# A change to a kernel

A Trainium2 kernel in Tile for eight cores. Each change is traced through the code before it is run; then its result is given, and at the end why.

## The inputs

From the reference program:

~~~python
D_MODEL = 1024
BATCH = 1
SEQ = 1024
DEPTH = 2
CHUNK = 64
N_META = 16
N_PAD = CHUNK - N_META
N_MIXERS = 2
RMS_EPS = 1e-6
L2_EPS = 1e-6
GDN_QK_HEADS = 8
GDN_V_HEADS = 16
GDN_HEAD_DIM = 128
GDN_CONV = 4
GDN_KEY_DIM = GDN_QK_HEADS * GDN_HEAD_DIM
GDN_VAL_DIM = GDN_V_HEADS * GDN_HEAD_DIM
GDN_QKV_DIM = 2 * GDN_KEY_DIM + GDN_VAL_DIM
GDN_IN = GDN_QKV_DIM + GDN_VAL_DIM + 2 * GDN_V_HEADS
ML_HEADS = 4
ML_QK_DIM = 128
ML_V_DIM = 256
ML_GATE_CAP = 15.0
ML_QK_TOT = ML_HEADS * ML_QK_DIM
ML_V_TOT = ML_HEADS * ML_V_DIM
ML_IN = 2 * ML_QK_TOT + 2 * ML_V_TOT + 2 * ML_HEADS
FFN_DIM = 2816
FFN_CONV = 3
N_GDN_LAYERS = (DEPTH + 1) // 2
N_ML_LAYERS = DEPTH // 2
kernel_name = "hybrid_gdn_mlstm_convffn_trunk"
_drawn_inputs = setup_float32
def setup_float32(seed: int = 0) -> dict:
    key = jax.random.key(0)
    ks = jax.random.split(key, 20)
    f32 = jnp.float32
    nrm = lambda k, shape, s: jax.random.normal(k, shape, f32) * s
    x = nrm(ks[0], (BATCH, SEQ, D_MODEL), 1.0)
    meta_tokens = nrm(ks[1], (N_META, D_MODEL), 1.0)
    norm_w = 1.0 + nrm(ks[2], (DEPTH, 4, D_MODEL), 0.05)
    gdn_w_in = nrm(ks[3], (N_GDN_LAYERS, D_MODEL, GDN_IN), D_MODEL ** -0.5)
    gdn_conv_w = nrm(ks[4], (N_GDN_LAYERS, GDN_CONV, GDN_QKV_DIM), GDN_CONV ** -0.5)
    gdn_a_log = jnp.log(jax.random.uniform(ks[5], (N_GDN_LAYERS, GDN_V_HEADS), f32, 1.0, 16.0))
    dt = jnp.exp(jax.random.uniform(ks[6], (N_GDN_LAYERS, GDN_V_HEADS), f32, np.log(1e-3), np.log(1e-1)))
    gdn_dt_bias = dt + jnp.log(-jnp.expm1(-dt))
    gdn_norm_w = 1.0 + nrm(ks[7], (N_GDN_LAYERS, GDN_HEAD_DIM), 0.05)
    gdn_w_out = nrm(ks[8], (N_GDN_LAYERS, GDN_VAL_DIM, D_MODEL), GDN_VAL_DIM ** -0.5)
    ml_w_in = nrm(ks[9], (N_ML_LAYERS, D_MODEL, ML_IN), D_MODEL ** -0.5)
    ig_b = nrm(ks[10], (N_ML_LAYERS, ML_HEADS), 0.1)
    fg_b = jnp.linspace(3.0, 6.0, ML_HEADS, dtype=f32)[None] + nrm(ks[11], (N_ML_LAYERS, ML_HEADS), 0.1)
    ml_gate_b = jnp.concatenate([ig_b, fg_b], -1)
    ml_norm_w = 1.0 + nrm(ks[12], (N_ML_LAYERS, ML_V_TOT), 0.05)
    ml_w_out = nrm(ks[13], (N_ML_LAYERS, ML_V_TOT, D_MODEL), ML_V_TOT ** -0.5)
    ffn_w_up = nrm(ks[14], (DEPTH, D_MODEL, 2 * FFN_DIM), D_MODEL ** -0.5)
    ffn_conv_w = nrm(ks[15], (DEPTH, FFN_CONV, 2 * FFN_DIM), FFN_CONV ** -0.5)
    ffn_conv_b = nrm(ks[16], (DEPTH, 2 * FFN_DIM), 0.01)
    ffn_w_down = nrm(ks[17], (DEPTH, FFN_DIM, D_MODEL), FFN_DIM ** -0.5)
    return {"x": x, "meta_tokens": meta_tokens, "norm_w": norm_w,
            "gdn_w_in": gdn_w_in, "gdn_conv_w": gdn_conv_w, "gdn_a_log": gdn_a_log,
            "gdn_dt_bias": gdn_dt_bias, "gdn_norm_w": gdn_norm_w, "gdn_w_out": gdn_w_out,
            "ml_w_in": ml_w_in, "ml_gate_b": ml_gate_b, "ml_norm_w": ml_norm_w, "ml_w_out": ml_w_out,
            "ffn_w_up": ffn_w_up, "ffn_conv_w": ffn_conv_w, "ffn_conv_b": ffn_conv_b, "ffn_w_down": ffn_w_down}
def setup_float32(seed=0):
    import zlib
    import numpy as np
    out = dict(_drawn_inputs(seed))
    spreads = {}
    factors = {'ffn_conv_b': 4.202}
    for name, (base, spread) in spreads.items():
        noise = np.random.default_rng([zlib.crc32(name.encode()), seed]).standard_normal(out[name].shape)
        drawn = base * np.exp(spread * noise) if base else spread * noise
        out[name] = __import__('jax').numpy.asarray(drawn.astype(out[name].dtype))
    for name, factor in factors.items():
        out[name] = (out[name] * factor).astype(out[name].dtype)
    return out
def setup_inputs():
    return {k: jnp.asarray(v).astype(jnp.bfloat16) for k, v in setup_float32(0).items()}
~~~

## The kernel

This version passes the check below. Parts that the changes do not touch are left out, as marked.

~~~python
import math
import concourse.bass as bass
from concourse import mybir
F32 = mybir.dt.float32
BF = mybir.dt.bfloat16
AF = mybir.ActivationFunctionType
OP = mybir.AluOpType
D = 1024
NM = 16
EPS = 1e-6
HALF = 512
FF = 352
def input_shard_spec():
    return {}
def kernel(tc, ins, outs):
    nc = tc.nc
    out = outs[0]
    G = [list(range(8))]
    pid = nc.partition_id()
    V, S, P, T, Q = nc.vector, nc.scalar, nc.gpsimd, nc.tensor, nc.sync
    from contextlib import ExitStack
    es = ExitStack()
    cst = es.enter_context(tc.sbuf_pool(name="cst", bufs=1))
    wp = es.enter_context(tc.sbuf_pool(name="wp", bufs=1))
    res = es.enter_context(tc.sbuf_pool(name="res", bufs=1))
    psm = es.enter_context(tc.psum_pool(name="psm", bufs=1))
    pin_ins = [None]
    last_silu = [None]
    last_lnexp = [None]
    def nosync(a, b):
        tc.add_manual_dep(a.ins, b.ins.name, mybir.DependencyInfo(mybir.DependencyClass.NoSync, mybir.DependencyReason.DATA), reason="act table order")
    def pin():
        i = S.preload_act_table_set("natural_log_exp_and_others")
        if last_silu[0] is not None:
            nosync(i, last_silu[0])
        pin_ins[0] = i
    def act(o, i, f, **kw):
        r = S.activation(o, i, f, **kw)
        if f == AF.Silu:
            if last_lnexp[0] is not None:
                nosync(r, last_lnexp[0])
            last_silu[0] = r
        elif f in (AF.Ln, AF.Exp):
            if pin_ins[0] is not None:
                nosync(r, pin_ins[0])
            last_lnexp[0] = r
        return r
    def mm_ps(dt=F32, n=512):
        return psm.tile([128, n], dt, name="mm", tag="mm", bufs=5)
    def sm_ps():
        return psm.tile([128, 512], F32, name="sm", tag="sm", bufs=1)
    def acc_ps(i):
        return psm.tile([128, 512], F32, name=f"acc{i}", tag=f"acc{i}", bufs=1)
    x2 = ins["x"][0]
    xpool = ExitStack()
    xp = xpool.enter_context(tc.sbuf_pool(name="xp", bufs=1, side="right"))
    xt = []
    for t in range(8):
        a = xp.tile([128, D], BF, name=f"xt{t}", tag="xt", bufs=4)
        Q.dma_start(out=a[:], in_=x2[128 * t:128 * (t + 1), :])
        xt.append(a)
        if t == 0:
            xm = xp.tile([16, D], BF, name="xm")
            Q.dma_start(out=xm[:], in_=ins["meta_tokens"][:, :])
            nwr = xp.tile([64, 128], BF, name="nwr")
            Q.dma_start(out=nwr[:], in_=ins["norm_w"].rearrange("i n (k p) -> (i n k) p", p=128))
    win = xp.tile([128, 8, 772], BF, name="win")
    gw = ins["gdn_w_in"][0]
    def wsl(ap2, c0, n):
        return ap2[:, bass.ds(c0, n)].rearrange("(k p) c -> p k c", p=128)
    Q.dma_start(out=win[:, :, 0:128], in_=wsl(gw, pid * 128, 128))
    Q.dma_start(out=win[:, :, 128:256], in_=wsl(gw, pid * 128 + 1024, 128))
    gall = xp.tile([128, 8, 32], BF, name="gall")
    Q.dma_start(out=gall[:], in_=gw[:, 6144:6176].rearrange("(k p) c -> p k c", p=128))
    cwr = xp.tile([4, 512], BF, name="cwr")
    cw = ins["gdn_conv_w"][0]
    Q.dma_start(out=cwr[:, 0:128], in_=cw[:, bass.ds(pid * 128, 128)])
    Q.dma_start(out=cwr[:, 128:256], in_=cw[:, bass.ds(pid * 128 + 1024, 128)])
    Q.dma_start(out=cwr[:, 256:512], in_=cw[:, bass.ds(pid * 256 + 2048, 256)])
    alb = xp.tile([128, 16], BF, name="alb")
    dtb = xp.tile([128, 16], BF, name="dtb")
    Q.dma_start(out=alb[:], in_=ins["gdn_a_log"][0].partition_broadcast(128))
    Q.dma_start(out=dtb[:], in_=ins["gdn_dt_bias"][0].partition_broadcast(128))
    Q.dma_start(out=win[:, :, 256:512], in_=wsl(gw, pid * 256 + 2048, 256))
    Q.dma_start(out=win[:, :, 512:768], in_=wsl(gw, pid * 256 + 4096, 256))
    gnr = xp.tile([2, 128], BF, name="gnr")
    Q.dma_start(out=gnr[0:1, :], in_=ins["gdn_norm_w"][0:1, :])
    Q.dma_start(out=gnr[1:2, :], in_=ins["ml_norm_w"][0:1, bass.ds(pid * 128, 128)])
    xo = xp.tile([128, D], BF, name="xo")
    Q.dma_start(out=xo[0:64, :], in_=x2[bass.ds(pid * 64, 64), :])
    Q.dma_start(out=xo[64:128, :], in_=x2[bass.ds(pid * 64 + 512, 64), :])
    mo = xp.tile([2, D], BF, name="mo")
    Q.dma_start(out=mo[:], in_=ins["meta_tokens"][bass.ds(pid * 2, 2), :])
    fr = []
    for i in range(2):
        a = xp.tile([4, 704], BF, name=f"fr{i}")
        for u in range(2):
            Q.dma_start(out=a[0:3, u * FF:(u + 1) * FF], in_=ins["ffn_conv_w"][i][:, bass.ds(pid * FF + u * 2816, FF)])
            Q.dma_start(out=a[3:4, u * FF:(u + 1) * FF], in_=ins["ffn_conv_b"][i:i + 1, bass.ds(pid * FF + u * 2816, FF)])
        fr.append(a)
    wout = wp.tile([128, 16, D], BF, name="wout", tag="wout")
    wo = ins["gdn_w_out"][0].rearrange("(k p) d -> p k d", p=128)
    for i in range(4):
        Q.dma_start(out=wout[:, 4 * i:4 * i + 4, :], in_=wo[:, 4 * i:4 * i + 4, :])
    def load_up(i):
        w = wp.tile([128, 8, 704], BF, name=f"wup{i}", tag="wup")
        u = ins["ffn_w_up"][i]
        Q.dma_start(out=w[:, :, 0:FF], in_=wsl(u, pid * FF, FF))
        Q.dma_start(out=w[:, :, FF:704], in_=wsl(u, pid * FF + 2816, FF))
        return w
    JS = [(0, 128), (128, 128), (256, 96)]
    def load_down(i):
        w = wlate.tile([128, 3, 8, D], BF, name=f"wd{i}", tag="wd")
        u = ins["ffn_w_down"][i].rearrange("(s c) d -> c s d", c=FF)
        for j, (c0, n) in enumerate(JS):
            for h in range(2):
                Q.dma_start(out=w[0:n, j, 4 * h:4 * h + 4, :], in_=u[c0:c0 + n, 4 * h:4 * h + 4, :])
        return w
    wup0 = load_up(0)
    mlw = ins["ml_w_in"][0]
    hd = pid // 2
    mall = cst.tile([128, 8, 8], BF, name="mall")
    Q.dma_start(out=mall[:], in_=mlw[:, 3072:3080].rearrange("(k p) c -> p k c", p=128))
    mgb = cst.tile([128, 8], BF, name="mgb")
    Q.dma_start(out=mgb[:], in_=ins["ml_gate_b"][0].partition_broadcast(128))
    pin()
    ident = cst.tile([128, 128], BF, name="ident")
    identf = cst.tile([128, 128], F32, name="identf")
    triU = cst.tile([128, 128], F32, name="triU")
    strL = cst.tile([128, 128], F32, name="strL")
    strLb = cst.tile([128, 128], BF, name="strLb")
    triUb = cst.tile([128, 128], BF, name="triUb")
    blk = cst.tile([128, 4, 32], BF, name="blk")
    lmc = cst.tile([128, 5, 32], BF, name="lmc")
    x2m = cst.tile([128, 32], BF, name="x2m")
    mneg = cst.tile([128, 4, 128], BF, name="mneg")
    mnegf = cst.tile([128, 128], F32, name="mnegf")
    ones = cst.tile([128, 128], BF, name="ones")
    onesf = cst.tile([128, 128], F32, name="onesf")
    vmask = cst.tile([128, 9], F32, name="vmask")
    eps_t = cst.tile([128, 1], F32, name="eps_t")
    qsc_t = cst.tile([128, 1], F32, name="qsc_t")
# ... lines 143 to 145 left out
    V.memset(qsc_t[:], -0.5 * math.log(128.0))
    def sel(ap, pattern, base, cm, op, fill):
        P.affine_select(out=ap, in_=ap, compare_op=op, fill=fill, base=base, pattern=pattern, channel_multiplier=cm)
    for t_ in (ident, identf):
        V.memset(t_[:], 0.0)
# ... lines 151 to 162 left out
    for s in (1, 2, 4, 8, 16, 32, 64):
        m = cst.tile([128, 128], BF, name=f"lm{s}")
# ... lines 165 to 181 left out
    nwc = cst.tile([128, 64], F32, name="nwc")
# ... lines 183 to 185 left out
    colw = cst.tile([128, 18], F32, name="colw")
# ... lines 187 to 193 left out
    for i in range(2):
        c = cst.tile([128, 6, 4], F32, name=f"fcw{i}")
# ... lines 196 to 204 left out
    def nw(i, n, k):
        return nwc[:, (i * 4 + n) * 8 + k:(i * 4 + n) * 8 + k + 1]
    P.tensor_copy(win[:, :, 768:770], gall[:, :, bass.ds(pid * 2, 2)])
    P.tensor_copy(win[:, :, 770:772], gall[:, :, bass.ds(pid * 2 + 16, 2)])
    for k in range(8):
        V.tensor_scalar(out=win[:, k, :], in0=win[:, k, :], scalar1=nw(0, 0, k), scalar2=None, op0=OP.mult)
    gbt = cst.tile([128, 2], F32, name="gbt")
    def prep_ml():
        Q.dma_start(out=mwin[:, :, 0:128], in_=wsl(mlw, hd * 128, 128))
        Q.dma_start(out=mwin[:, :, 128:256], in_=wsl(mlw, hd * 128 + 512, 128))
        Q.dma_start(out=mwin[:, :, 256:384], in_=wsl(mlw, pid * 128 + 1024, 128))
        Q.dma_start(out=mwin[:, :, 384:512], in_=wsl(mlw, pid * 128 + 2048, 128))
        P.tensor_copy(wmg[:, :, 0:1], mall[:, :, bass.ds(hd, 1)])
        P.tensor_copy(wmg[:, :, 1:2], mall[:, :, bass.ds(hd + 4, 1)])
        P.tensor_copy(gbt[:, 0:1], mgb[:, bass.ds(hd, 1)])
        P.tensor_copy(gbt[:, 1:2], mgb[:, bass.ds(hd + 4, 1)])
        for k in range(8):
            V.tensor_scalar(out=mwin[:, k, :], in0=mwin[:, k, :], scalar1=nw(1, 0, k), scalar2=None, op0=OP.mult)
            V.tensor_scalar(out=wmg[:, k, :], in0=wmg[:, k, :], scalar1=nw(1, 0, k), scalar2=None, op0=OP.mult)
    def fold_up(w, i):
        for k in range(8):
            V.tensor_scalar(out=w[:, k, :], in0=w[:, k, :], scalar1=nw(i, 2, k), scalar2=None, op0=OP.mult)
    def rsqrt_act(dst, src, n_mean, bias2=0.0, tmp=None):
        p = src.shape[0]
        tmp = src if tmp is None else tmp
        act(tmp, src, AF.Ln, bias=eps_t[0:p, :], scale=1.0 / n_mean)
        act(dst, tmp, AF.Exp, bias=bias2, scale=-0.5)
    gp = ExitStack()
    g1 = gp.enter_context(tc.sbuf_pool(name="g1", bufs=1))
    hT = xp.tile([128, 8, 1040], BF, name="hT")
    ssx = cst.tile([128, 9], F32, name="ssx")
    rsx = cst.tile([128, 9], F32, name="rsx")
    V.memset(ssx[:], 1.0)
    tlist = [(xm, 16, 0)] + [(xt[t], 128, t + 1) for t in range(8)]
    for grp in ([0, 1, 2], [3, 4], [5, 6], [7, 8]):
        for ti in grp:
            a, p, c = tlist[ti]
            junk = xp.tile([128, D], BF, name="junk", tag="junk", bufs=1)
# ... lines 243 to 248 left out
        for ti in grp:
            a, p, c = tlist[ti]
            xn = xp.tile([128, D], BF, name="xn", tag="xn", bufs=2)
            V.tensor_scalar(out=xn[0:p, :], in0=a[0:p, :], scalar1=rsx[0:p, c:c + 1], scalar2=None, op0=OP.mult)
            ps = mm_ps(BF, 1024)
            pv = ps[:].rearrange("p (k t) -> p k t", k=8)
# ... lines 255 to 261 left out
    NA, NB = 66, 64
    hsA = res.tile([128, 8, NA], F32, name="hsA")
    hsB = res.tile([128, 8, NB], F32, name="hsB")
    def load_res():
        for kk in range(1):
            ps = mm_ps(BF, 1024)
            pv = ps[:].rearrange("p (k t) -> p k t", k=8)
            for k in range(8):
                T.transpose(pv[:, k, :], xo[:, 128 * k:128 * k + 128], ident[:])
            V.tensor_copy(hsA[:, :, 0:64], pv[:, :, 0:64])
            V.tensor_copy(hsB[:], pv[:, :, 64:128])
            ps = mm_ps(BF, 1024)
            pv = ps[:, 0:16].rearrange("p (k t) -> p k t", k=8)
            for k in range(8):
                T.transpose(pv[:, k, :], mo[:, 128 * k:128 * k + 128], ident[0:2, 0:2])
            V.tensor_copy(hsA[:, :, 64:66], pv[:, :, :])
    GRP = [(0, 16), (16, 512), (528, 512)]
    def proj_mm(ps, c0, M, col, n):
        for k in range(8):
            T.matmul(ps[0:M, 0:n], win[:, k, c0:c0 + M], hT[:, k, col:col + n], start=(k == 0), stop=(k == 7))
    dg = xp.tile([128, 16, 128], BF, name="dg")
    for i in range(16):
        V.tensor_scalar(out=dg[:, i, :], in0=ident[:], scalar1=colw[:, i:i + 1], scalar2=None, op0=OP.mult)
    kq = g1.tile([128, 9, 2, 128], BF, name="kq")
    vT = g1.tile([128, 9, 2, 128], BF, name="vT")
    V.memset(kq[:, 0, :, :], 0.0)
    V.memset(vT[:, 0, :, :], 0.0)
    zs = g1.tile([128, 2, 1040], BF, name="zs")
    raws = []
    for ct in range(4):
        raws.append(None)
    def grid(t, sl, gi):
        if gi == 0:
            return t[:, 0, sl, 0:16]
        return t[:, 1 + 4 * (gi - 1):5 + 4 * (gi - 1), sl, :]
    sil = xp.tile([128, 2, 1040], BF, name="sil")
    for ct in (1, 0, 2, 3):
        raws[ct] = xp.tile([128, 1043], BF, name="raw", tag="raw", bufs=2)
# ... lines 300 to 322 left out
    gsb = g1.tile([128, 9, 4], F32, name="gsb")
# ... lines 324 to 327 left out
    for ct in (1, 0):
        for gi, (c0, n) in enumerate(GRP):
            sq = g1.tile([128, 512], BF, name="sq", tag="sq", bufs=2)
# ... lines 331 to 333 left out
            rb = g1.tile([128, 512], BF, name="rb", tag="rb", bufs=2)
# ... lines 335 to 341 left out
    beta = g1.tile([128, 9, 2], F32, name="beta")
    nbeta = g1.tile([128, 9, 2], F32, name="nbeta")
    gcol = g1.tile([128, 9, 2], F32, name="gcol")
    gt1 = g1.tile([128, 9, 2], F32, name="gt1")
    gt2 = g1.tile([128, 9, 2], F32, name="gt2")
    alv = g1.tile([128, 2], F32, name="alv")
    dtv = g1.tile([128, 2], F32, name="dtv")
# ... lines 349 to 351 left out
    act(gt1[:], gsb[:, :, 0:2], AF.Exp, scale=-1.0)
    V.tensor_scalar(out=gt1[:], in0=gt1[:], scalar1=1.0, scalar2=None, op0=OP.add)
    V.reciprocal(beta[:], gt1[:])
    V.tensor_scalar(out=nbeta[:], in0=beta[:], scalar1=-1.0, scalar2=None, op0=OP.mult)
    bc9 = lambda a: a[:].unsqueeze(1).to_broadcast([128, 9, 2])
    V.tensor_tensor(out=gt1[:], in0=gsb[:, :, 2:4], in1=bc9(dtv), op=OP.add)
    act(gt2[:], gt1[:], AF.Abs)
    act(gt2[:], gt2[:], AF.Exp, scale=-1.0)
    act(gt2[:], gt2[:], AF.Ln, bias=1.0)
    V.tensor_scalar(out=gt1[:], in0=gt1[:], scalar1=0.0, scalar2=None, op0=OP.max)
    V.tensor_add(gt1[:], gt1[:], gt2[:])
    V.tensor_tensor(out=gt1[:], in0=gt1[:], in1=bc9(alv), op=OP.mult)
    V.scalar_tensor_tensor(out=gcol[:], in0=gt1[:], scalar=-1.0, in1=vmask[:].unsqueeze(2).to_broadcast([128, 9, 2]), op0=OP.mult, op1=OP.mult)
# ... lines 365 to 368 left out
    ghl = g1.tile([128, 2, 18], F32, name="ghl")
    ghb = g1.tile([128, 18], BF, name="ghb")
# ... lines 371 to 373 left out
    eg = g1.tile([128, 36], F32, name="eg")
    act(eg[:], ps[:, 0:36], AF.Exp)
    bexp = g1.tile([128, 18], F32, name="bexp")
    V.tensor_mul(bexp[:], beta[:].rearrange("p c h -> p (c h)"), eg[:, 0:18])
    betaf = beta[:].rearrange("p c h -> p (c h)")
    nbf = nbeta[:].rearrange("p c h -> p (c h)")
    for h in range(2):
        for gi, (c0, n) in enumerate(GRP):
            ps = mm_ps()
            proj_mm(ps, 512 + 128 * h, 128, c0, n)
            S.copy(zs[:, h, c0:c0 + n], ps[:, 0:n])
    load_res()
    xpool.close()
    rA = res.tile([128, 8, 2, NA], BF, name="rA")
    rB = res.tile([128, 8, 2, NB], BF, name="rB")
    oA = [res.tile([128, 8, NA], BF, name=f"oA{h}") for h in range(2)]
    oB = [res.tile([128, 8, NB], BF, name=f"oB{h}") for h in range(2)]
    oraw = g1.tile([128, 2, 1040], BF, name="oraw")
    St = [None]
    def a2a(dst, src):
        with tc.collective(replica_groups=G, shared_outs=[d for d in dst], sems=len(dst)) as cc:
            incs = []
            for i, (d, s) in enumerate(zip(dst, src)):
                incs.append(cc.remote_dma_broadcast_einops(d, s, remote_sem=cc.sems[i], rearrange="R p S f -> S p R f"))
            for i, d in enumerate(dst):
                cc.wait_inc(cc.sems[i], incs[i], acquire=[d])
    def bc(ap, shape):
        return ap.to_broadcast(shape)
    def chunk_prep(cs, g2):
        n_c = len(cs)
        nm = 2 * n_c
        m0 = 2 * cs[0]
        W = nm * 128
        kta = g2.tile([128, 4, 256], BF, name="kta", tag="kta", bufs=4)
        uw = g2.tile([128, 4, 256], BF, name="uw", tag="uw", bufs=4)
        PcT = g2.tile([128, 4, 128], BF, name="PcT", tag="PcT", bufs=4)
        qe = g2.tile([128, 4, 128], BF, name="qe", tag="qe", bufs=4)
        gtri = g2.tile([128, 2, 4, 128], BF, name="gtri", tag="gtri", bufs=3)
        for i, c in enumerate(cs):
            CH[c] = (kta, uw, PcT, qe, 2 * i)
        for i in range(nm):
            for e in range(2):
                V.tensor_scalar(out=gtri[:, e, i, :], in0=triUb[:], scalar1=ghl[:, e, m0 + i:m0 + i + 1], scalar2=None, op0=OP.mult)
        gtf = [gtri[:, e].rearrange("p m t -> p (m t)")[:, 0:W] for e in range(2)]
        ps = mm_ps()
        T.matmul(ps[:, 0:W], strLb[:], gtf[0], start=True, stop=False)
        T.matmul(ps[:, 0:W], strLb[:], gtf[1], start=False, stop=False)
        T.matmul(ps[:, 0:W], ident[:], mneg[:].rearrange("p m t -> p (m t)")[:, 0:W], start=False, stop=True)
        decT = g2.tile([128, 4, 128], BF, name="decT", tag="decT", bufs=3)
        dTf = decT[:].rearrange("p m t -> p (m t)")
        act(dTf[:, 0:W], ps[:, 0:W], AF.Exp)
        yield
        ps = mm_ps()
        T.matmul(ps[:, 0:W], ones[:], gtf[0], start=True, stop=False)
        T.matmul(ps[:, 0:W], ones[:], gtf[1], start=False, stop=True)
        eGb = g2.tile([128, 4, 128], BF, name="eGb", tag="eGb", bufs=3)
        gt = g2.tile([128, 4], F32, name="gt", tag="gt", bufs=4)
        act(eGb[:].rearrange("p m t -> p (m t)")[:, 0:W], ps[:, 0:W], AF.Exp)
        act(gt[:, 0:nm], ps[:, 0:W].rearrange("p (m t) -> p m t", t=128)[:, :, 127], AF.Exp)
        yield
        ps = mm_ps()
        pv = ps[:].rearrange("p (c a t) -> p c a t", c=2, a=2)
        for i, c in enumerate(cs):
            T.matmul(ps[:, 256 * i:256 * i + 256], kq[:, c, 0, :], kq[:, c, :, :].rearrange("p a t -> p (a t)"), start=True, stop=True)
        kks = g2.tile([128, 2, 128], BF, name="kks", tag="kks", bufs=3)
        V.tensor_tensor(out=kks[:, 0:n_c, :], in0=pv[:, 0:n_c, 0, :], in1=bc(strL[:].unsqueeze(1), [128, n_c, 128]), op=OP.mult)
        ktav = kta[:, 0:nm, :].rearrange("p (c h) t -> p c h t", h=2)
        dv4 = decT[:].rearrange("p (c h) t -> p c h t", h=2)[:, 0:n_c]
        V.tensor_tensor(out=ktav[:, :, :, 128:256], in0=bc(pv[:, 0:n_c, 1, :].unsqueeze(2), [128, n_c, 2, 128]), in1=dv4, op=OP.mult)
        yield
        pst = mm_ps(BF, 1024)
        for i in range(nm):
            T.transpose(pst[:, 128 * i:128 * i + 128], decT[:, i, :], ident[:])
        Nn = g2.tile([128, 4, 128], BF, name="Nn", tag="Nn", bufs=3)
        for i in range(nm):
            V.scalar_tensor_tensor(out=Nn[:, i, :], in0=pst[:, 128 * i:128 * i + 128], scalar=nbf[:, m0 + i:m0 + i + 1], in1=kks[:, i // 2, :], op0=OP.mult, op1=OP.mult)
        V.tensor_tensor(out=Nn[:, 0:nm, :], in0=Nn[:, 0:nm, :], in1=bc(ident[:].unsqueeze(1), [128, nm, 128]), op=OP.add)
        yield
        def t4(name, bufs):
            return g2.tile([128, 4, 128], BF, name=name, tag=name, bufs=bufs)
        def tc_(name, bufs):
            return g2.tile([128, 4, 32], BF, name=name, tag=name, bufs=bufs)
        def expand(o, c):
            V.tensor_tensor(out=o[:, 0:nm].rearrange("p m (b t) -> p m b t", b=4), in0=bc(c[:, 0:nm].unsqueeze(2), [128, nm, 4, 32]),
                            in1=bc(blk[:].unsqueeze(1), [128, nm, 4, 32]), op=OP.mult)
        def mv(p, w):
            return p[:, 0:nm * w].rearrange("p (m t) -> p m t", t=w)
        fl_ = lambda t_: t_[:].rearrange("p m t -> p (m t)")
        Nbd = t4("Nbd", 3)
        V.tensor_tensor(out=Nbd[:, 0:nm], in0=Nn[:, 0:nm], in1=bc(blk[:].rearrange("p b t -> p (b t)").unsqueeze(1), [128, nm, 128]), op=OP.mult)
        Xc = tc_("Xc", 6)
        for q in range(4):
            qs = slice(32 * q, 32 * q + 32)
            V.tensor_tensor(out=Xc[qs, 0:nm], in0=Nn[qs, 0:nm, qs], in1=bc(x2m[qs].unsqueeze(1), [32, nm, 32]), op=OP.mult)
        Tc = tc_("Tc", 6)
        V.transpose(fl_(Tc)[:, 0:32 * nm], fl_(Xc)[:, 0:32 * nm])
        Xb = t4("Xb", 6)
        expand(Xb, Xc)
        yield
        pst = mm_ps(BF, 1024)
        for i, c in enumerate(cs):
            T.transpose(pst[:, 128 * i:128 * i + 128], kq[:, c, 0, :], ident[:])
            for h in range(2):
                j = 2 + 2 * i + h
                T.transpose(pst[:, 128 * j:128 * j + 128], vT[:, c, h, :], ident[:])
        rhsb = g2.tile([128, 4, 256], BF, name="rhsb", tag="rhsb", bufs=3)
        for i in range(nm):
            kp = pst[:, 128 * (i // 2):128 * (i // 2) + 128]
            vp = pst[:, 256 + 128 * i:384 + 128 * i]
            S.mul(rhsb[:, i, 128:256], kp, bexp[:, m0 + i:m0 + i + 1])
            S.mul(rhsb[:, i, 0:128], vp, betaf[:, m0 + i:m0 + i + 1])
            S.mul(kta[:, i, 0:128], kp, eg[:, 18 + m0 + i:19 + m0 + i])
        yield
        for li_, s in enumerate((2, 4, 8, 16)):
            ps = mm_ps()
            for i in range(nm):
                T.matmul(ps[:, 32 * i:32 * i + 32], Nbd[:, i, :], Tc[:, i, :], start=True, stop=True)
            Yc = tc_("Yc", 3)
            V.tensor_tensor(out=Yc[:, 0:nm], in0=mv(ps, 32), in1=bc(lmc[:, li_ + 1, :].unsqueeze(1), [128, nm, 32]), op=OP.mult)
            ps = mm_ps()
            for i in range(nm):
                T.matmul(ps[:, 32 * i:32 * i + 32], Xb[:, i, :], Yc[:, i, :], start=True, stop=True)
            Tc = tc_("Tc", 6)
            S.copy(fl_(Tc)[:, 0:32 * nm], ps[:, 0:32 * nm])
            Xc = tc_("Xc", 6)
            V.transpose(fl_(Xc)[:, 0:32 * nm], fl_(Tc)[:, 0:32 * nm])
            Xb = t4("Xb", 6)
            expand(Xb, Xc)
            yield
        qd = g2.tile([128, 4, 128], BF, name="qd", tag="qd", bufs=3)
        for i, c in enumerate(cs):
            V.tensor_tensor(out=qd[:, 2 * i:2 * i + 2, :], in0=bc(kq[:, c, 1, :].unsqueeze(1), [128, 2, 128]), in1=eGb[:, 2 * i:2 * i + 2, :], op=OP.mult)
        Tb = t4("Tb", 6)
        expand(Tb, Tc)
        for s in (32, 64):
            ps = mm_ps()
            for i in range(nm):
                T.matmul(ps[:, 128 * i:128 * i + 128], Nn[:, i, :], Tb[:, i, :], start=True, stop=True)
            Y = t4("Y", 3)
            V.tensor_tensor(out=Y[:, 0:nm], in0=mv(ps, 128), in1=bc(lmask[s][:].unsqueeze(1), [128, nm, 128]), op=OP.mult)
            yield
            ps2 = mm_ps()
            for i in range(nm):
                T.matmul(ps2[:, 128 * i:128 * i + 128], Xb[:, i, :], Y[:, i, :], start=True, stop=True)
            Tb = t4("Tb", 6)
            S.copy(fl_(Tb)[:, 0:W], ps2[:, 0:W])
            if s == 32:
                ps3 = mm_ps()
                for i in range(nm):
                    T.matmul(ps3[:, 128 * i:128 * i + 128], Y[:, i, :], Xb[:, i, :], start=True, stop=True)
                Xb = t4("Xb", 6)
                S.copy(fl_(Xb)[:, 0:W], ps3[:, 0:W])
            yield
        Tm = Tb
        for i, c in enumerate(cs):
            ps = mm_ps()
            for h in range(2):
                T.matmul(ps[:, 256 * h:256 * h + 256], Tm[:, 2 * i + h, :], rhsb[:, 2 * i + h, :], start=True, stop=True)
            m = 2 * i
            S.copy(uw[:, m:m + 2, :].rearrange("p m t -> p (m t)"), ps[:])
            ps = mm_ps()
            for h in range(2):
                T.matmul(ps[:, 256 * h:256 * h + 256], uw[:, m + h, 128:256], kta[:, m + h, :], start=True, stop=True)
            pv = ps[:].rearrange("p (h t) -> p h t", h=2)
            for h in range(2):
                V.scalar_tensor_tensor(out=PcT[:, m + h, :], in0=ident[:], scalar=gt[:, 2 * i + h:2 * i + h + 1], in1=pv[:, h, 0:128], op0=OP.mult, op1=OP.subtract)
            V.tensor_tensor(out=qe[:, m:m + 2, :], in0=qd[:, 2 * i:2 * i + 2, :], in1=pv[:, :, 128:256], op=OP.subtract)
            yield
    CH = {}
    def scan(cs):
        for c in cs:
            kta, uw, PcT, qe, m = CH[c]
            if c < 8:
                ps = acc_ps(0)
                for h in range(2):
                    sl = slice(128 * h, 128 * h + 128)
                    if c > 0:
                        T.matmul(ps[:, sl], PcT[:, m + h, :], St[c][:, h, :], start=True, stop=False)
                    T.matmul(ps[:, sl], kta[:, m + h, 0:128], uw[:, m + h, 0:128], start=(c == 0), stop=True)
                Sn = g1.tile([128, 2, 128], BF, name="Sn", tag="Sn", bufs=3)
                S.copy(Sn[:].rearrange("p h t -> p (h t)"), ps[:, 0:256])
                St.append(Sn)
            w = 16 if c == 0 else 128
            ps = acc_ps(1)
            for h in range(2):
                o = ps[:, w * h:w * h + w]
                if c > 0:
                    T.matmul(o, St[c][:, h, :], qe[:, m + h, :], start=True, stop=False)
                T.matmul(o, uw[:, m + h, 0:128], kta[:, m + h, 128:128 + w], start=(c == 0), stop=True)
            k0 = 0 if c == 0 else 16 + 128 * (c - 1)
            S.copy(oraw[:, :, k0:k0 + w], ps[:, 0:2 * w].rearrange("p (h t) -> p h t", h=2))
            yield
    def run(gens):
        gens = list(gens)
        while gens:
            for g in list(gens):
                if next(g, StopIteration) is StopIteration:
                    gens.remove(g)
    def o_norm(h, col, n):
        src = oraw[:, h, col:col + n]
        sq = g1.tile([128, 512], BF, name="sq", tag="sq", bufs=2)
# ... lines 575 to 578 left out
        e = g1.tile([128, 512], F32, name="ze", tag="ze", bufs=1)
        act(e[:, 0:n], z, AF.Exp, scale=-1.0)
        V.tensor_scalar(out=e[:, 0:n], in0=e[:, 0:n], scalar1=1e18, scalar2=None, op0=OP.min)
        act(e[:, 0:n], e[:, 0:n], AF.Ln, bias=1.0)
        act(p2[:, 0:n], p2[:, 0:n], AF.Ln, bias=eps_t[:], scale=1.0 / 128.0)
        V.scalar_tensor_tensor(out=e[:, 0:n], in0=p2[:, 0:n], scalar=0.5, in1=e[:, 0:n], op0=OP.mult, op1=OP.add)
        rb = g1.tile([128, 512], BF, name="rb", tag="rb", bufs=2)
        act(rb[:, 0:n], e[:, 0:n], AF.Exp, scale=-1.0)
        ob = g1.tile([128, 512], BF, name="ob", tag="ob", bufs=2)
        V.scalar_tensor_tensor(out=ob[:, 0:n], in0=src, scalar=gnw, in1=rb[:, 0:n], op0=OP.mult, op1=OP.mult)
        return ob, z
    def gdn_out(half):
        for h in range(2):
            ob, z = o_norm(h, 16 + 512 * half, 512)
            dst = (oA if half == 0 else oB)[h]
            V.tensor_mul(dst[:, :, 0:64], ob[:].rearrange("p (s f) -> p s f", s=8), z.rearrange("p (s f) -> p s f", s=8))
            if half == 0:
                ob, z = o_norm(h, 0, 16)
                V.tensor_mul(dst[:, :, 64:66], ob[:, 0:16].rearrange("p (s f) -> p s f", s=8), z.rearrange("p (s f) -> p s f", s=8))
        r = rA if half == 0 else rB
        a2a([r[:, :, h, :] for h in range(2)], [(oA if half == 0 else oB)[h][:] for h in range(2)])
    fold_up(wup0, 0)
    g2p = ExitStack()
    g2 = g2p.enter_context(tc.sbuf_pool(name="g2", bufs=1, side="right", reuse_waits="tile"))
    run([chunk_prep([0, 1], g2), chunk_prep([2, 3], g2), chunk_prep([4], g2)])
    run([scan(range(5)), chunk_prep([5, 6], g2), chunk_prep([7, 8], g2)])
    gdn_out(0)
    run([scan(range(5, 9))])
    gdn_out(1)
    g2p.close()
    wlp = ExitStack()
    wlate = wlp.enter_context(tc.sbuf_pool(name="wlate", bufs=1, side="right", reuse_waits="tile"))
    wd0 = load_down(0)
    hgA = wlate.tile([128, 8, 8, NA], BF, name="hgA")
    hgB = wlate.tile([128, 8, 8, NB], BF, name="hgB")
    HS = [hsA, hsB]
    NT = [NA, NB]
    HG = [hgA, hgB]
    hn = [res.tile([128, 8, NT[i]], BF, name=f"hn{i}") for i in range(2)]
    def sumsq(src, n, tag):
        sq = res.tile([128, 8, NA], BF, name="sqr", tag="sqr", bufs=2)
        if isinstance(src, list):
            for i, s in enumerate(src):
                act(sq[:, 4 * i:4 * i + 4, 0:n], s, AF.Square)
# ... lines 623 to 627 left out
        r = res.tile([128, NA], F32, name="rsv", tag="rsv", bufs=4)
        rsqrt_act(r[:, 0:n], p[:, 0:n], D)
        return r
    def mix_tail(half, accs, li, ni, last=False):
# ... lines 632 to 634 left out
        tmp = res.tile([128, 8, NA], F32, name="mtmp", tag="mtmp", bufs=1)
# ... lines 636 to 642 left out
        V.tensor_tensor(out=hn[half][:], in0=hs[:], in1=bc(r2[:, 0:n].unsqueeze(1), [128, 8, n]), op=OP.mult)
# ... lines 644 to 647 left out
    def hview(half, k):
        return HG[half][:, :, k, 0:64]
    def hmeta(k):
        return hgA[:, :, k, 64:66]
    for half in range(2):
# ... lines 653 to 655 left out
        for dt in range(8):
            o = accs[dt // 4][:, (dt % 4) * n:(dt % 4) * n + n]
            for kt in range(16):
                T.matmul(o, wout[:, kt, 128 * dt:128 * dt + 128], r[:, kt // 2, kt % 2, :], start=(kt == 0), stop=(kt == 15))
        mix_tail(half, accs, 0, 1)
    gp.close()
    def ffn(li, wup, wd, last):
        fs = ExitStack()
        f1 = fs.enter_context(tc.sbuf_pool(name=f"f{li}", bufs=1))
        us = []
        for t in range(6):
            u = f1.tile([128, 1042], BF, name=f"u{t}")
            V.memset(u[:, 0:2], 0.0)
            us.append(u)
        actv = [[f1.tile([128, 8, NT[half]], BF, name=f"act{half}{j}") for j in range(3)] for half in range(2)]
        ra = [[f1.tile([128, 8, NT[half]], BF, name=f"ra{half}{j}") for j in range(3)] for half in range(2)]
        cw = fcw[li]
        for half in range(2):
            for j, (c0, M) in enumerate(JS):
                for u in range(2):
                    t = 3 * u + j
                    cs = u * FF + c0
                    ps = mm_ps()
                    for k in range(8):
                        T.matmul(ps[0:M, :], wup[:, k, cs:cs + M], hview(half, k), start=(k == 0), stop=(k == 7))
                    S.copy(us[t][0:M, 18 + 512 * half:530 + 512 * half], ps[0:M, :])
                    if half == 0:
                        ps = mm_ps()
                        for k in range(8):
                            T.matmul(ps[0:M, 0:16], wup[:, k, cs:cs + M], hmeta(k), start=(k == 0), stop=(k == 7))
                        S.copy(us[t][0:M, 2:18], ps[0:M, 0:16])
                lo, n = (0, 528) if half == 0 else (528, 512)
                cv = []
                for u in range(2):
                    t = 3 * u + j
                    w = lambda a: cw[0:M, t, a:a + 1]
                    us_ = us[t]
                    c1 = f1.tile([128, 528], F32, name="c1", tag="c1", bufs=2)
                    c2 = f1.tile([128, 528], F32, name="c2", tag="c2", bufs=2)
                    c3 = f1.tile([128, 528], BF, name="c3", tag="c3", bufs=4)
                    V.tensor_scalar(out=c1[0:M, 0:n], in0=us_[0:M, lo:lo + n], scalar1=w(0), scalar2=w(3), op0=OP.mult, op1=OP.add)
                    V.scalar_tensor_tensor(out=c2[0:M, 0:n], in0=us_[0:M, lo + 1:lo + 1 + n], scalar=w(1), in1=c1[0:M, 0:n], op0=OP.mult, op1=OP.add)
                    V.scalar_tensor_tensor(out=c3[0:M, 0:n], in0=us_[0:M, lo + 2:lo + 2 + n], scalar=w(2), in1=c2[0:M, 0:n], op0=OP.mult, op1=OP.add)
                    cv.append(c3)
                sg = f1.tile([128, 528], BF, name="sg", tag="sg", bufs=2)
                act(sg[0:M, 0:n], cv[0][0:M, 0:n], AF.Silu)
                a = actv[half][j]
                x0 = 16 if half == 0 else 0
                V.tensor_mul(a[0:M, :, 0:64], sg[0:M, x0:x0 + 512].rearrange("p (s f) -> p s f", s=8), cv[1][0:M, x0:x0 + 512].rearrange("p (s f) -> p s f", s=8))
                if half == 0:
                    V.tensor_mul(a[0:M, :, 64:66], sg[0:M, 0:16].rearrange("p (s f) -> p s f", s=8), cv[1][0:M, 0:16].rearrange("p (s f) -> p s f", s=8))
                a2a([ra[half][j][0:M]], [a[0:M]])
        pin()
        for half in range(2):
            n = NT[half]
            accs = [acc_ps(0), acc_ps(1)]
            for dt in range(8):
                o = accs[dt // 4][:, (dt % 4) * n:(dt % 4) * n + n]
                i = 0
                for j, (c0, M) in enumerate(JS):
                    for s in range(8):
                        T.matmul(o, wd[0:M, j, s, 128 * dt:128 * dt + 128], ra[half][j][0:M, s, :], start=(i == 0), stop=(i == 23))
                        i += 1
            mix_tail(half, accs, li, 3, last)
        fs.close()
    mwp = ExitStack()
    mwpool = mwp.enter_context(tc.sbuf_pool(name="mwp", bufs=1))
    mwin = mwpool.tile([128, 8, 512], BF, name="mwin")
    wmg = mwpool.tile([128, 8, 2], BF, name="wmg")
    prep_ml()
    ffn(0, wup0, wd0, False)
    wup1 = load_up(1)
    fold_up(wup1, 1)
    wd1 = load_down(1)
    mwo = wp.tile([128, 8, D], BF, name="mwo", tag="wout")
    Q.dma_start(out=mwo[:], in_=ins["ml_w_out"][0].rearrange("(k p) d -> p k d", p=128))
    ms = ExitStack()
    m1 = ms.enter_context(tc.sbuf_pool(name="m1", bufs=1))
    lrow = m1.tile([1, 2, 1040], F32, name="lrow")
    lg = m1.tile([128, 10, 2], F32, name="lg")
    V.memset(lg[:], 0.0)
    ps = sm_ps()
    pv = ps[:, 0:18].rearrange("p (c g) -> p c g", g=2)
    mc = m1.tile([128, 8, 16], BF, name="mc")
    V.tensor_copy(mc[:].rearrange("p k (r t) -> p r k t", t=2), hgA[:, :, :, 64:66])
    for k in range(8):
        T.matmul(pv[0:16, 0, :], mc[:, k, :], wmg[:, k, :], start=(k == 0), stop=(k == 7))
    V.tensor_copy(lg[0:16, 0, :], pv[0:16, 0, :])
    li, lf = lrow[:, 0, :], lrow[:, 1, :]
    bb = m1.tile([1, 1040], F32, name="bb")[:]
    mm_ = m1.tile([1, 1040], F32, name="mrow")[:]
    zr = m1.tile([1, 1], F32, name="zr")
    V.memset(zr[:], 0.0)
    Rb = m1.tile([128, 1040], F32, name="Rb")
    fl = m1.tile([128, 1040], F32, name="fl")
    Rd = m1.tile([128, 8, 128], F32, name="Rd")
    Rd0 = m1.tile([16, 16], F32, name="Rd0")
    cjc = m1.tile([128, 9], F32, name="cjc")
    ld = m1.tile([128, 10, 2], F32, name="ld")
    pad = m1.tile([1, 1], F32, name="pad")
    def ml_gates(half):
# ... lines 757 to 768 left out
        for a0, a1 in segs:
            x = lg[:, a0:a1, :]
            V.tensor_tensor(out=x, in0=x, in1=gbt[:].unsqueeze(1).to_broadcast([128, a1 - a0, 2]), op=OP.add)
            V.tensor_scalar(out=x, in0=x, scalar1=300.0, scalar2=None, op0=OP.min)
            d = ld[:, a0:a1, :]
            act(d, x, AF.Exp, scale=2.0 / 15.0)
            V.tensor_scalar(out=d, in0=d, scalar1=1.0, scalar2=None, op0=OP.add)
            V.reciprocal(d, d)
            V.tensor_scalar(out=x, in0=d, scalar1=-30.0, scalar2=15.0, op0=OP.mult, op1=OP.add)
            act(d, x, AF.Exp, scale=-1.0)
            act(d, d, AF.Ln, bias=1.0)
            V.tensor_scalar(out=x[:, :, 1], in0=d[:, :, 1], scalar1=-1.0, scalar2=None, op0=OP.mult)
        if half == 0:
            V.scalar_tensor_tensor(out=pad[:], in0=lg[0:1, 9, 1:2], scalar=48.0, in1=lg[0:1, 9, 0:1], op0=OP.mult, op1=OP.max)
# ... lines 783 to 794 left out
        V.tensor_tensor_scan(out=mm_[:, sl], data0=lf[:, sl], data1=li[:, sl], initial=(pad[:] if half == 0 else mm_[:, lo - 1:lo]), op0=OP.add, op1=OP.max)
        V.tensor_tensor_scan(out=bb[:, sl], data0=lf[:, sl], data1=zr[:].to_broadcast([1, n]), initial=(0.0 if half == 0 else bb[:, lo - 1:lo]), op0=OP.add, op1=OP.add)
# ... lines 797 to 813 left out
        V.tensor_tensor(out=Rd[:, 4 * half:4 * half + 4, :], in0=Rb[:, 16 + 512 * half:528 + 512 * half].rearrange("p (c t) -> p c t", c=4), in1=bc(mnegf[:].unsqueeze(1), [128, 4, 128]), op=OP.add)
    for half in range(2):
        ml_gates(half)
    qk = m1.tile([128, 2, 1040], BF, name="qk")
    og = m1.tile([128, 1040], BF, name="og")
    vt = m1.tile([128, 9, 128], BF, name="vt")
    vch = m1.tile([128, 1040], BF, name="vch")
    for ct in (0, 1, 2, 3):
        for gi, (c0, n) in enumerate(GRP):
            ps = mm_ps()
            for k in range(8):
                rhs = hmeta(k) if gi == 0 else hview(gi - 1, k)
                T.matmul(ps[:, 0:n], mwin[:, k, 128 * ct:128 * ct + 128], rhs, start=(k == 0), stop=(k == 7))
            if ct == 0:
                V.tensor_scalar(out=qk[:, 0, c0:c0 + n], in0=ps[:, 0:n], scalar1=128.0 ** -0.5, scalar2=None, op0=OP.mult)
            elif ct == 1:
                V.tensor_copy(qk[:, 1, c0:c0 + n], ps[:, 0:n])
            elif ct == 2:
                V.tensor_copy(vch[:, c0:c0 + n], ps[:, 0:n])
            else:
                e = m1.tile([128, 512], F32, name="oe", tag="oe", bufs=1)
                V.tensor_scalar(out=e[:, 0:n], in0=ps[:, 0:n], scalar1=-40.0, scalar2=None, op0=OP.max)
                act(e[:, 0:n], e[:, 0:n], AF.Exp, scale=-1.0)
                act(e[:, 0:n], e[:, 0:n], AF.Ln, bias=1.0)
                act(og[:, c0:c0 + n], e[:, 0:n], AF.Exp, scale=-1.0)
                V.tensor_scalar(out=og[:, c0:c0 + n], in0=og[:, c0:c0 + n], scalar1=mnw, scalar2=None, op0=OP.mult)
    for grp in ((0, 1, 2, 3, 4), (5, 6, 7, 8)):
        ps = mm_ps(BF, 1024)
# ... lines 842 to 845 left out
    mh = [m1.tile([128, 8, NT[i]], BF, name=f"mh{i}") for i in range(2)]
    mg = [m1.tile([128, 8, NT[i]], BF, name=f"mg{i}") for i in range(2)]
    rh = [m1.tile([128, 8, NT[i]], BF, name=f"rh{i}") for i in range(2)]
    rg = [m1.tile([128, 8, NT[i]], BF, name=f"rg{i}") for i in range(2)]
    def attend(units, n, q0, num, den):
        for ui, (j, st, dia) in enumerate(units):
# ... lines 852 to 856 left out
            E = m1.tile([128, 512], BF, name="E", tag="E", bufs=3)
            d = 0
            if dia is not None:
                d = dia.shape[-1]
                act(E[0:p, 0:d], dia, AF.Exp, bias=cjc[0:p, j:j + 1])
            if w > d:
                act(E[0:p, d:w], Rb[0:p, q0 + st + d:q0 + n], AF.Exp, bias=cjc[0:p, j:j + 1])
            wD = m1.tile([128, 512], BF, name="wD", tag="wD", bufs=3)
# ... lines 865 to 868 left out
    def finish_h(n, q0, num, den, dst):
        dab = m1.tile([128, 512], F32, name="dab", tag="dab", bufs=1)
        act(dab[:, 0:n], den[:, 0:n], AF.Abs)
        V.tensor_tensor(out=dab[:, 0:n], in0=dab[:, 0:n], in1=fl[:, q0:q0 + n], op=OP.max)
        act(dab[:, 0:n], dab[:, 0:n], AF.Ln)
        act(dab[:, 0:n], dab[:, 0:n], AF.Exp, scale=-1.0)
        V.tensor_tensor(out=dst, in0=num[:, 0:n].rearrange("p (s f) -> p s f", s=8), in1=dab[:, 0:n].rearrange("p (s f) -> p s f", s=8), op=OP.mult)
    for half in range(2):
        q0 = 16 + 512 * half
        num, den = acc_ps(0), acc_ps(1)
        units = [(0, 0, None)]
        for j in range(1, 5 + 4 * half):
            if j <= 4 * half:
                units.append((j, 0, None))
            else:
                units.append((j, 128 * (j - 1 - 4 * half), Rd[:, j - 1, :]))
# ... lines 885 to 893 left out
    for half in range(2):
        n = NT[half]
        sq = res.tile([128, 8, NA], BF, name="sqr", tag="sqr", bufs=2)
# ... lines 897 to 901 left out
        rs = m1.tile([128, 4, NA], F32, name="rs4", tag="rs4", bufs=2)
        rsf = rs[:].rearrange("p h t -> p (h t)")[:, 0:4 * n]
        rsqrt_act(rsf, p[:, 0:4 * n], 256.0, tmp=rsf)
        xg = m1.tile([128, 8, NA], BF, name="xg", tag="xg", bufs=2)
        V.tensor_mul(xg[:, :, 0:n], rh[half][:], rg[half][:])
        xr = m1.tile([128, 8, NA], BF, name="xr", tag="xr", bufs=2)
        V.tensor_tensor(out=xr[:, :, 0:n].rearrange("p (h e) t -> p h e t", e=2), in0=xg[:, :, 0:n].rearrange("p (h e) t -> p h e t", e=2),
                        in1=bc(rsf.rearrange("p (h t) -> p h t", h=4).unsqueeze(2), [128, 4, 2, n]), op=OP.mult)
        accs = [acc_ps(0), acc_ps(1)]
        for dt in range(8):
            o = accs[dt // 4][:, (dt % 4) * n:(dt % 4) * n + n]
            for kt in range(8):
                T.matmul(o, mwo[:, kt, 128 * dt:128 * dt + 128], xr[:, kt, 0:n], start=(kt == 0), stop=(kt == 7))
        mix_tail(half, accs, 1, 1)
    ms.close()
    mwp.close()
    ffn(1, wup1, wd1, True)
    fps = ExitStack()
    finp = fps.enter_context(tc.sbuf_pool(name="finp", bufs=1))
    fgt = [finp.tile([64, 8, D], BF, name=f"fg{half}") for half in range(2)]
    for half in range(2):
        fin = finp.tile([64, D], BF, name=f"fin{half}")
        for kk in range(2):
            ps = mm_ps()
            for k in range(4):
                T.transpose(ps[0:64, 128 * k:128 * k + 128], HS[half][:, 4 * kk + k, 0:64], identf[:])
            S.copy(fin[:, 512 * kk:512 * kk + 512], ps[0:64, :])
        fg = fgt[half]
        with tc.collective(replica_groups=G, shared_outs=[fg[:]], sems=1) as cc:
            inc = cc.remote_dma_broadcast_einops(fg[:], fin[:], remote_sem=cc.sems[0], repeat="R p f -> S p R f")
            cc.wait_inc(cc.sems[0], inc, acquire=[fg[:]])
        Q.dma_start(out=out[0, 512 * half:512 * half + 512, :].rearrange("(r p) d -> p r d", p=64), in_=fg[:])
    fps.close()
    wlp.close()
    es.close()
~~~

## The check

Each version is built for the chip and then run in the instruction-level simulator with its race detector on. The run must end, and the outputs must be finite and agree with the reference within bounds. A version can fail by a data race, a semaphore race, a deadlock, NaN or inf, wrong values, a read of memory that it has not written, or a refusal by the build. The simulator fills memory that was never written with NaN and refuses most reads of bytes that still belong to an earlier tile. Tile gives a tile its slot at its first write; tiles of one tag take their slots in the order in which the code first writes them, while other ready work may be reordered; a deadlock over slots is found when the kernel is built.

## Change 1, to the kernel above

~~~diff
--- before.py
+++ after.py
@@ -102,18 +102,23 @@
     wo = ins["gdn_w_out"][0].rearrange("(k p) d -> p k d", p=128)
     for i in range(4):
         Q.dma_start(out=wout[:, 4 * i:4 * i + 4, :], in_=wo[:, 4 * i:4 * i + 4, :])
-    def load_up(i):
+    def load_up(i, gt_=None):
         w = wp.tile([128, 8, 704], BF, name=f"wup{i}", tag="wup")
         u = ins["ffn_w_up"][i]
+        if gt_:
+            gt_(w[0:1, 7, 0:2])
+            gt_(w[0:1, 7, 702:704])
         Q.dma_start(out=w[:, :, 0:FF], in_=wsl(u, pid * FF, FF))
         Q.dma_start(out=w[:, :, FF:704], in_=wsl(u, pid * FF + 2816, FF))
         return w
     JS = [(0, 128), (128, 128), (256, 96)]
-    def load_down(i):
-        w = wlate.tile([128, 3, 8, D], BF, name=f"wd{i}", tag="wd")
+    def load_down(i, gt_=None):
+        w = wdpool.tile([128, 3, 8, D], BF, name=f"wd{i}", tag="wd")
         u = ins["ffn_w_down"][i].rearrange("(s c) d -> c s d", c=FF)
         for j, (c0, n) in enumerate(JS):
             for h in range(2):
+                if gt_:
+                    gt_(w[0:1, j, 4 * h, 0:2])
                 Q.dma_start(out=w[0:n, j, 4 * h:4 * h + 4, :], in_=u[c0:c0 + n, 4 * h:4 * h + 4, :])
         return w
     wup0 = load_up(0)
@@ -384,6 +389,9 @@
             S.copy(zs[:, h, c0:c0 + n], ps[:, 0:n])
     load_res()
     xpool.close()
+    wdp = ExitStack()
+    wdpool = wdp.enter_context(tc.sbuf_pool(name="wdp", bufs=1, side="right", reuse_waits="tile"))
+    wd0 = load_down(0)
     rA = res.tile([128, 8, 2, NA], BF, name="rA")
     rB = res.tile([128, 8, 2, NB], BF, name="rB")
     oA = [res.tile([128, 8, NA], BF, name=f"oA{h}") for h in range(2)]
@@ -408,7 +416,9 @@
         uw = g2.tile([128, 4, 256], BF, name="uw", tag="uw", bufs=4)
         PcT = g2.tile([128, 4, 128], BF, name="PcT", tag="PcT", bufs=4)
         qe = g2.tile([128, 4, 128], BF, name="qe", tag="qe", bufs=4)
-        gtri = g2.tile([128, 2, 4, 128], BF, name="gtri", tag="gtri", bufs=3)
+        eGb = qd = qe
+        rhsb = uw
+        gtri = g2.tile([128, 2, 4, 128], BF, name="gtri", tag="gtri", bufs=2)
         for i, c in enumerate(cs):
             CH[c] = (kta, uw, PcT, qe, 2 * i)
         for i in range(nm):
@@ -426,7 +436,6 @@
         ps = mm_ps()
         T.matmul(ps[:, 0:W], ones[:], gtf[0], start=True, stop=False)
         T.matmul(ps[:, 0:W], ones[:], gtf[1], start=False, stop=True)
-        eGb = g2.tile([128, 4, 128], BF, name="eGb", tag="eGb", bufs=3)
         gt = g2.tile([128, 4], F32, name="gt", tag="gt", bufs=4)
         act(eGb[:].rearrange("p m t -> p (m t)")[:, 0:W], ps[:, 0:W], AF.Exp)
         act(gt[:, 0:nm], ps[:, 0:W].rearrange("p (m t) -> p m t", t=128)[:, :, 127], AF.Exp)
@@ -467,7 +476,7 @@
             V.tensor_tensor(out=Xc[qs, 0:nm], in0=Nn[qs, 0:nm, qs], in1=bc(x2m[qs].unsqueeze(1), [32, nm, 32]), op=OP.mult)
         Tc = tc_("Tc", 6)
         V.transpose(fl_(Tc)[:, 0:32 * nm], fl_(Xc)[:, 0:32 * nm])
-        Xb = t4("Xb", 6)
+        Xb = t4("Xb", 5)
         expand(Xb, Xc)
         yield
         pst = mm_ps(BF, 1024)
@@ -476,7 +485,6 @@
             for h in range(2):
                 j = 2 + 2 * i + h
                 T.transpose(pst[:, 128 * j:128 * j + 128], vT[:, c, h, :], ident[:])
-        rhsb = g2.tile([128, 4, 256], BF, name="rhsb", tag="rhsb", bufs=3)
         for i in range(nm):
             kp = pst[:, 128 * (i // 2):128 * (i // 2) + 128]
             vp = pst[:, 256 + 128 * i:384 + 128 * i]
@@ -497,13 +505,12 @@
             S.copy(fl_(Tc)[:, 0:32 * nm], ps[:, 0:32 * nm])
             Xc = tc_("Xc", 6)
             V.transpose(fl_(Xc)[:, 0:32 * nm], fl_(Tc)[:, 0:32 * nm])
-            Xb = t4("Xb", 6)
+            Xb = t4("Xb", 5)
             expand(Xb, Xc)
             yield
-        qd = g2.tile([128, 4, 128], BF, name="qd", tag="qd", bufs=3)
         for i, c in enumerate(cs):
             V.tensor_tensor(out=qd[:, 2 * i:2 * i + 2, :], in0=bc(kq[:, c, 1, :].unsqueeze(1), [128, 2, 128]), in1=eGb[:, 2 * i:2 * i + 2, :], op=OP.mult)
-        Tb = t4("Tb", 6)
+        Tb = t4("Tb", 4)
         expand(Tb, Tc)
         for s in (32, 64):
             ps = mm_ps()
@@ -515,13 +522,13 @@
             ps2 = mm_ps()
             for i in range(nm):
                 T.matmul(ps2[:, 128 * i:128 * i + 128], Xb[:, i, :], Y[:, i, :], start=True, stop=True)
-            Tb = t4("Tb", 6)
+            Tb = t4("Tb", 4)
             S.copy(fl_(Tb)[:, 0:W], ps2[:, 0:W])
             if s == 32:
                 ps3 = mm_ps()
                 for i in range(nm):
                     T.matmul(ps3[:, 128 * i:128 * i + 128], Y[:, i, :], Xb[:, i, :], start=True, stop=True)
-                Xb = t4("Xb", 6)
+                Xb = t4("Xb", 5)
                 S.copy(fl_(Xb)[:, 0:W], ps3[:, 0:W])
             yield
         Tm = Tb
@@ -599,7 +606,7 @@
         a2a([r[:, :, h, :] for h in range(2)], [(oA if half == 0 else oB)[h][:] for h in range(2)])
     fold_up(wup0, 0)
     g2p = ExitStack()
-    g2 = g2p.enter_context(tc.sbuf_pool(name="g2", bufs=1, side="right", reuse_waits="tile"))
+    g2 = g2p.enter_context(tc.sbuf_pool(name="g2", bufs=1))
     run([chunk_prep([0, 1], g2), chunk_prep([2, 3], g2), chunk_prep([4], g2)])
     run([scan(range(5)), chunk_prep([5, 6], g2), chunk_prep([7, 8], g2)])
     gdn_out(0)
@@ -608,7 +615,6 @@
     g2p.close()
     wlp = ExitStack()
     wlate = wlp.enter_context(tc.sbuf_pool(name="wlate", bufs=1, side="right", reuse_waits="tile"))
-    wd0 = load_down(0)
     hgA = wlate.tile([128, 8, 8, NA], BF, name="hgA")
     hgB = wlate.tile([128, 8, 8, NB], BF, name="hgB")
     HS = [hsA, hsB]
@@ -722,13 +728,18 @@
     mwpool = mwp.enter_context(tc.sbuf_pool(name="mwp", bufs=1))
     mwin = mwpool.tile([128, 8, 512], BF, name="mwin")
     wmg = mwpool.tile([128, 8, 2], BF, name="wmg")
+    def gate(ap):
+        V.tensor_copy(ap, hgB[0:1, 7, 7, 62:64])
+    gate(mwin[0:1, 7, 510:512])
     prep_ml()
+    mwo = wp.tile([128, 8, D], BF, name="mwo", tag="wout")
+    for i in range(2):
+        gate(mwo[0:1, 4 * i + 3, D - 2:D])
+        Q.dma_start(out=mwo[:, 4 * i:4 * i + 4, :], in_=ins["ml_w_out"][0].rearrange("(k p) d -> p k d", p=128)[:, 4 * i:4 * i + 4, :])
     ffn(0, wup0, wd0, False)
-    wup1 = load_up(1)
+    wup1 = load_up(1, gate)
+    wd1 = load_down(1, gate)
     fold_up(wup1, 1)
-    wd1 = load_down(1)
-    mwo = wp.tile([128, 8, D], BF, name="mwo", tag="wout")
-    Q.dma_start(out=mwo[:], in_=ins["ml_w_out"][0].rearrange("(k p) d -> p k d", p=128))
     ms = ExitStack()
     m1 = ms.enter_context(tc.sbuf_pool(name="m1", bufs=1))
     lrow = m1.tile([1, 2, 1040], F32, name="lrow")
@@ -933,4 +944,5 @@
         Q.dma_start(out=out[0, 512 * half:512 * half + 512, :].rearrange("(r p) d -> p r d", p=64), in_=fg[:])
     fps.close()
     wlp.close()
+    wdp.close()
     es.close()
~~~

### Trace

1. The diff, in order.
 - `load_up`: optional two-element gates on `wup` (wp, bufs 1).
 - `load_down`: `wd` moves from `wlate` to the new `wdpool`, with optional gates.
 - After `xpool.close()`: a right-side pool `wdp`, and `wd0 = load_down(0)` moved up.
 - `chunk_prep`: `eGb = qd = qe`, `rhsb = uw`; `gtri` bufs 3 to 2; `Xb` 6 to 5; `Tb` 6 to 4.
 - `g2` goes to the left side without `reuse_waits`.
 - Old `wd0` load removed.
 - `gate` reads `hgB[0:1, 7, 7, 62:64]`; `mwin`, `mwo`, `wup1`, `wd1` are gated. `mwo` loads before `ffn(0, ...)`, and `fold_up(wup1, 1)` follows `load_down(1, gate)`.
 - `wdp.close()` at the end.

2. Gates in the loaders. `V.tensor_copy(ap, hgB[...])` is a VectorE SBUF-to-SBUF bf16 copy on one partition, which is legal. For `wup1`, `w[0:1, 7, 0:2]` lies under the first DMA (columns 0:352) and `702:704` under the second. For `wd1`, `w[0:1, j, 4 * h, 0:2]` lies under the DMA of that j and h. Every gated element is overwritten by a DMA to the same tile, a WAW that Tile tracks and waits for by semaphore, so no gate value survives.

3. `wd0` moved up. The tile takes 3·8·1024·2 = 49152 bytes per partition, on the right where `xp` was. Its readers are `wd[0:M, j, s, ...]` with M = 128, 128, 96; the DMAs fill `w[0:n, ...]` for the same n. Rows 96 to 127 of j = 2 are unwritten and also unread. Pools on the right open as `wdp`, `wlate` and close as `wlate`, `wdp`, which nests. On the left `g2` opens above `g1` and closes before `gp.close()`.

4. Space. Printed `g2` bytes: kta 8192, uw 8192, PcT 4096, qe 4096, gtri 4096, decT 3072, gt 64, kks 1536, Nn 3072, Nbd 3072, Xc 1536, Tc 1536, Xb 5120, Yc 768, Tb 4096, Y 3072, total 55616. A complete total is not formed here, and no finding rests on it.

5. `eGb = qd = qe`. ScalarE writes `eGb` over 0:W; VectorE then writes `qd[:, 2i:2i+2]` with `in1=eGb[:, 2i:2i+2]`, the identical range. Later `qe[:, m:m+2]` is `qd` minus `pv[:, :, 128:256]`, with m = 2i, again the identical range. Is an in-place VectorE operation safe here? The Trainium skill's danger is partial overlap under a two-port mode; here the overlap is exact, and `tensor_tensor` has no two-port mode. Values stay right.

6. `rhsb = uw`. `rhsb` is written as `[:, i, 128:256]` and `[:, i, 0:128]`. For i = 0 both matmuls read `rhsb` rows 0 and 1 into PSUM, then `S.copy(uw[:, 0:2])` overwrites them. For i = 1 rows 2 and 3 are still untouched. The matmul into `PcT`'s PSUM reads the new `uw`. Dependencies are on one tile, RAW then WAR, so the ordering is tracked.

7. Slots of `qe` and `uw`, now first written earlier. There are five preps and four slots. The fifth `qe` is written in the second segment of `chunk_prep([7, 8])`, in round 2 of the second `run`. It needs the first `qe` released, whose readers are scan c = 0 (round 1) and c = 1 (round 2, listed before the preps). Those use `acc0`, `acc1` and `Sn`, and wait for nothing from the fifth prep. The fifth `uw` comes later still. Neither blocks.

8. `gtri` at two slots. The first `run` has three generators: `chunk_prep([0, 1])`, `chunk_prep([2, 3])`, `chunk_prep([4])`; call them A, B, C. `run` calls `next` on each in turn, so round 1 is A's first segment, B's first, C's first; round 2 starts with A's second.
 - A seg 1: writes gtri#1 (slot 0) by `V.tensor_scalar`, then mm#1 by `T.matmul(ps[:, 0:W], strLb[:], gtf[0], start=True, ...)`.
 - B seg 1: gtri#2 (slot 1), mm#2.
 - C seg 1: gtri#3, no slot left; then mm#3 from gtri#3.
 - A seg 2: mm#4 by `T.matmul(ps[:, 0:W], ones[:], gtf[0], ...)` and `gtf[1]`, the last readers of gtri#1.

 In the unchanged kernel gtri#3 had the third slot.

9. Can A's second segment simply run ahead and free slot 0? Numbering mm from this run, its matmuls write mm#4, tag `mm`, bufs 5. Free PSUM slots are not the obstacle. Tiles of one tag are first written in code order, so mm#4 cannot be first written before mm#3. The first write of mm#3 is C's `strLb` matmul with `gtf[0]`, whose operand is gtri#3. That gives:
 - gtri#3 waits for gtri#1's release;
 - gtri#1's release waits for the `ones` matmuls into mm#4;
 - mm#4 waits for the first write of mm#3;
 - mm#3 waits for gtri#3.

 This is a closed cycle. Could B's release of gtri#2 serve instead? Its last readers write mm#5, which stands behind mm#4 in the same tag. Could the `mneg` matmul open mm#3? It comes third in the same accumulation group with `start=False`, and writes the same range after the `gtf` matmuls. Neither way out exists.

10. Does a left-out line break the cycle? The first two segments of `chunk_prep` are printed whole, as are `run` and `mm_ps`, so the cycle rests on printed code.

11. `Xb` at 5 and `Tb` at 4 under the same test. At the start of an `Xb` round three are live. A's new `Xb` takes a fourth slot, B's the fifth; C's needs A's old one, whose reader is the matmul with A's `Yc`, earlier in that round. No cycle. In the s = 32 segment the old `Xb` is read by the `ps2` and `ps3` matmuls before the new one is written, again A first. For `Tb`: live 3, A's new one takes the fourth, B's needs A's old, read by A's `Nn` matmul before A's `Y`, which is earlier in code. These close.

12. Late moves. `gate` reads `hgB` after both halves' `mix_tail`; its filling sits in left-out lines of `mix_tail`, but `hview(1, k)` reads the same tile in `ffn` afterwards. `mwo` shares tag `wout` with `wout`, whose last reads are the `mix_tail(half, accs, 0, 1)` loop above, so the slot frees in time. `wd1`'s gates on VectorE wait for `ffn(0, ...)` to release `wd0`; all of that is earlier in code. No cycle there.

13. Weighing. Aliases, gates and moved loads hold on the printed lines. The one fault is the third `gtri` in a two-slot tag while three preps are staggered by `yield`, tied shut by the `mm` order. It needs no special schedule. Slots are settled when the kernel is built, before any value exists, so the forecast is a deadlock reported at build; the unformed space total is the lesser doubt.

Verdict before the run: it deadlocks (chance of passing: 8 in 100).

### Result

The version deadlocked.

~~~text
concourse.bass_interp.DeadlockException: Deadlock detected!
Tile ze_2029 (needed by I-2030, InstActivation from kernel.py::38) is waiting for a slot of tag 'ze' (without tag= or offset=, a tile's tag is its name) of pool 'g1' (bufs=1); all of that tag's slots are held by ze_2014.
Tile gtri_1031 (needed by I-1032, InstTensorScalarPtr from kernel.py::426) is waiting for a slot of tag 'gtri' (without tag= or offset=, a tile's tag is its name) of pool 'g2' (bufs=2); all of that tag's slots are held by gtri_1012, gtri_993.
If the tiles on a line above must be live at the same time, raise bufs= for their tag or give some of them another tag.
Core 0, ins I-1037, InstMatmult from kernel.py::429 deadlocked waiting for instruction I-1032, InstTensorScalarPtr from kernel.py::426 to complete in instruction I-1037
Core 0, ins I-1037, InstMatmult from kernel.py::429 deadlocked waiting for instruction I-1034, InstTensorScalarPtr from kernel.py::426 to complete in instruction I-1037
Core 0, ins I-1038, InstMatmult from kernel.py::430 deadlocked waiting for instruction I-1035, InstTensorScalarPtr from kernel.py::426 to complete in instruction I-1038
Core 0, ins I-1038, InstMatmult from kernel.py::430 deadlocked waiting for instruction I-1033, InstTensorScalarPtr from kernel.py::426 to complete in instruction I-1038
Core 0, ins I-1038, InstMatmult from kernel.py::430 deadlocked waiting for instruction I-1037, InstMatmult from kernel.py::429 to start in instruction I-1038
Core 0, ins I-1039, InstMatmult from kernel.py::431 deadlocked waiting for instruction I-1038, InstMatmult from kernel.py::430 to start in instruction I-1039
Core 0, ins I-1041, InstActivation from kernel.py::38 deadlocked waiting for instruction I-1039, InstMatmult from kernel.py::431 to complete in instruction I-1041
Core 0, ins I-1043, InstMatmult from kernel.py::437 deadlocked waiting for instruction I-1037, InstMatmult from kernel.py::429 to start in instruction I-1043
[cut]
~~~

## Why change 1 failed

Another version passed the same check. Against the failing version:

~~~diff
--- before.py
+++ after.py
@@ -432,7 +432,6 @@
         decT = g2.tile([128, 4, 128], BF, name="decT", tag="decT", bufs=3)
         dTf = decT[:].rearrange("p m t -> p (m t)")
         act(dTf[:, 0:W], ps[:, 0:W], AF.Exp)
-        yield
         ps = mm_ps()
         T.matmul(ps[:, 0:W], ones[:], gtf[0], start=True, stop=False)
         T.matmul(ps[:, 0:W], ones[:], gtf[1], start=False, stop=True)
~~~

The message says `gtri_1031` waits for a slot of `gtri` (bufs=2) held by `gtri_1012` and `gtri_993`. The cause is `gtri = ... bufs=2` with three staggered preps. The first segment of each prep writes `gtri` and reads it in the `strLb` matmuls; the `yield` puts its last readers, the `ones` matmuls, in the next segment. `run` therefore orders the first segments of [0, 1], [2, 3] and [4], then the second of [0, 1].

The third `gtri` needs the first freed. The first is freed only after I-1043, the `T.matmul(ps[:, 0:W], ones[:], gtf[0], ...)`, which the message shows waiting for I-1037 to start. I-1037 waits for I-1032 and I-1034, which write the third `gtri`: a closed cycle. The `mm` tag's code order of first writes, stated under the check, fits that wait; the message does not say whether it or TensorE order set it. The passing kernel had bufs=3.

The `ze_2029` line likely follows from the stopped scheduling: `ze` has bufs=1 in the passing kernel also.

The repair drops the `yield` ahead of the `ones` matmuls, so the first two preps' last readers of `gtri` precede the third prep's write. The slot is then freed by earlier code, which is a cure.

On a chip. The build stops while the instructions are being ordered, so no program exists and nothing reaches a chip.

The trace in hindsight. The forecast was right. Steps 8 and 9 decided it: two slots, three preps, and mm#4 held behind mm#3; I-1043 waiting for I-1037 confirms the numbering. Step 7 is false on one point: the first `qe` "whose readers are scan c = 0 (round 1) and c = 1". In `scan`, `qe` is read only under `if c > 0`, so c = 0 never reads it; of the scan steps c = 1 alone does, and the finding stands. The sums in steps 3 and 4, 49152 and 55616, recount correctly. The passing version has the same tiles and pools, so the space doubt of step 4, the aliases of steps 5 and 6 and the slots of step 11 are settled for the check. Step 12 leaned partly on left-out `mix_tail` lines, and said so.

To carry over. When a tag's bufs is cut below the number of interleaved generators that use it, check that each tile's last reader precedes the `yield` after which a later generator first writes that tag; otherwise follow the tag order of the tiles those readers write.
